# A change to a kernel

A Trainium2 kernel in raw Bass. Each change is traced through the code before it is run; then its result is given, and at the end why.

## The inputs

From the reference program:

~~~python
D_MODEL = 1024
BATCH = 1
SEQ = 512
DEPTH = 1
CHUNK = 64
D_MIX = D_MODEL
LRU_WIDTH = D_MIX // 4
LRU_HEADS = 4
LRU_HEAD_DIM = LRU_WIDTH // LRU_HEADS
CONV_WIDTH = 4
LRU_C = 8.0
FOX_WIDTH = D_MIX // 2
FOX_HEAD_DIM = 64
FOX_HEADS = FOX_WIDTH // FOX_HEAD_DIM
Q_BLOCK = 128
RWKV_WIDTH = D_MIX - LRU_WIDTH - FOX_WIDTH
RWKV_HEAD_DIM = 64
RWKV_HEADS = RWKV_WIDTH // RWKV_HEAD_DIM
DECAY_RANK = 32
AAA_RANK = 32
GATE_RANK = 64
N_GROUPS = 4
EXPERTS_PER_GROUP = 4
N_EXPERTS = N_GROUPS * EXPERTS_PER_GROUP
TOP_K = 2
D_EXPERT = 256
NORM_EPS = 1e-6
GN_EPS = 64e-5
LRU_COLS = 2 * LRU_WIDTH
FOX_COLS = 3 * FOX_WIDTH + FOX_HEADS
RWKV_COLS = 3 * RWKV_WIDTH + DECAY_RANK + AAA_RANK + GATE_RANK
D_IN = LRU_COLS + FOX_COLS + RWKV_COLS
DEPTH_2 = 2
CHUNK_2 = 128
RET_HEADS = 4
RET_QK_DIM = 128
RET_V_DIM = 256
RET_QK_WIDTH = RET_HEADS * RET_QK_DIM
RET_V_WIDTH = RET_HEADS * RET_V_DIM
GMLP_GROUPS = 4
GMLP_WIDTH = D_MODEL
GMLP_GROUP_DIM = GMLP_WIDTH // GMLP_GROUPS
def setup_inputs(seed=0):
    out = dict(first_inputs(seed))
    for name, value in second_inputs(seed + 1).items():
        if name != "x":
            out[name + "_2"] = value
    return out
def setup_inputs(seed=0):
    import zlib
    import numpy as np
    out = dict(_drawn_inputs(seed))
    spreads = {}
    factors = {'lru_ba': 8.0,
     'lru_bx': 8.0,
     'lru_norm_g': 3.165,
     'fox_qnorm_g': 3.039,
     'fox_knorm_g': 4.147,
     'fox_norm_g': 3.015,
     'rwkv_w2': 8.0,
     'rwkv_a0': 3.407,
     'rwkv_kk': 4.609,
     'rwkv_ka': 3.477,
     'rwkv_ln_g': 5.893,
     'rwkv_ln_b': 8.0,
     'norm2_g': 3.059,
     'router_gb': 3.899,
     'router_eb': 5.293,
     'b_ada_2': 3.19,
     'norm1_2': 8.0,
     'norm2_2': 6.185,
     'bs_gmlp_2': 4.513,
     'vnorm_gmlp_2': 28.388,
     'b_pool_2': 51.645,
     'pool_scale_2': 3.768,
     'final_norm_2': 7.975}
    for name, (base, spread) in spreads.items():
        noise = np.random.default_rng([zlib.crc32(name.encode()), seed]).standard_normal(out[name].shape)
        drawn = base * np.exp(spread * noise) if base else spread * noise
        out[name] = __import__('jax').numpy.asarray(drawn.astype(out[name].dtype))
    for name, factor in factors.items():
        out[name] = (out[name] * factor).astype(out[name].dtype)
    return out
~~~

## The kernel

This version passes the check below. Parts that the changes do not touch are left out, as marked.

~~~python
from contextlib import ExitStack, contextmanager
import concourse.bass as bass
import numpy as np
from concourse import mybir
F32 = mybir.dt.float32
F32R = mybir.dt.float32r
I32 = mybir.dt.int32
ALU = mybir.AluOpType
ACT = mybir.ActivationFunctionType
AX = mybir.AxisListType
P = 128
TOK = 512
TB = TOK // P
D = 1024
KT = D // P
SLAB_COLS = 256
SLAB = KT * SLAB_COLS
EPS = 1e-6
GN_EPS = 64e-5
IN1_PAIRS, OUT1_PAIRS = 6, 2
# ... lines 21 to 27 left out
LAYERS = 2
L_Q, L_K, L_V, L_G = 0, 1, 2, 4
L_VS, L_BR0, L_U, L_P, L_BR1 = 6, 8, 12, 14, 16
L_POOL, L_Y2 = 20, 22
L_WOUT, L_FF = 25, 27
# ... lines 33 to 40 left out
CH = 64
# ... lines 42 to 64 left out
INVERSE_LEVELS = 5
# ... lines 66 to 76 left out
class Steps:
    def __init__(self, eng, done):
        self.eng, self.done, self.n, self.own = eng, done, 0, 0
# ... lines 80 to 82 left out
    def __call__(self, ins, sem=None, value=None):
# ... lines 84 to 87 left out
        else:
            ins.then_inc(sem, 1)
            self.eng.wait_ge(sem, value)
    @contextmanager
    def loop(self, count, steps):
        base = self.n + self.own
        with self.eng.Fori(0, count) as i:
            self.n, self.own = base + i * steps, 0
            yield i
            assert self.own == steps, (self.own, steps)
        self.n, self.own = base + count * steps, 0
def build(nc, t):
    with ExitStack() as whole:
# ... lines 101 to 104 left out
        def sem(name):
            return whole.enter_context(nc.semaphore(name))
        lead = sb("lead", [P, 224])
        xT = sb("xT", [P, KT, TOK])
        h_hi = sb("h_hi", [P, KT, TOK], F32R)
        h_lo = sb("h_lo", [P, KT, TOK], F32R)
        raw = [sb(f"raw{j}", [P, SLAB]) for j in range(2)]
        w_hi = [sb(f"w_hi{j}", [P, SLAB], F32R) for j in range(2)]
        w_lo = [sb(f"w_lo{j}", [P, SLAB], F32R) for j in range(2)]
        T = sb("T", [P, 4, TOK])
        ident = sb("ident", [P, P])
# ... lines 116 to 120 left out
        raw_loaded = [sem(f"raw_loaded{j}") for j in range(2)]
        w_hi_ready = [sem(f"w_hi_ready{j}") for j in range(2)]
        w_lo_ready = [sem(f"w_lo_ready{j}") for j in range(2)]
        slab_done = [sem(f"slab_done{j}") for j in range(2)]
        slab_out = [sem(f"slab_out{j}") for j in range(2)]
        steps = {}
        loops_begun = sem("loops_begun")
        scalar_steps, vector_steps = sem("scalar_steps"), sem("vector_steps")
        x_loaded = [sem(f"x_loaded{n}") for n in range(4)]
        vec_loaded, out_stored = sem("vec_loaded"), sem("out_stored")
        ada_loaded = [sem(f"ada_loaded{n}") for n in range(ADA_RING)]
        ada_used, c_row_loaded, c_row_ready = sem("ada_used"), sem("c_row_loaded"), sem("c_row_ready")
# ... lines 133 to 138 stand in the diff
            return vec[rows, V1[name].start + i:V1[name].start + i + 1]
        def inner(eng, count):
            eng.sem_inc(loops_begun, 1)
            return eng.Fori(0, count)
        def split(act, m, j):
            act.wait_ge(raw_loaded[j], 16 * m + 16)
            if not isinstance(m, int) or m > 0:
                act.wait_ge(slab_done[j], m)
            act.copy(w_hi[j][:], raw[j][:]).then_inc(w_hi_ready[j], 1)
        def split_next(act, m, j):
            split(act, m + j, 1 - j)
        def remainder(pool, m, j):
# ... lines 151 to 156 stand in the diff
                pe.wait_ge(slab_out[j], m)
        def slab_rows(pe, m, j, hi, lo, ready=None):
            slab_starts(pe, m, j)
            for k in range(KT):
                if ready is not None:
                    pe.wait_ge(ready[0], ready[1] + k + 1)
                slab_piece(pe, j, k, hi, lo)
        def slab_piece(pe, j, k, hi, lo, at=None):
            for f in range(2):
                cols = slice(k * SLAB_COLS + f * P, k * SLAB_COLS + f * P + P)
                out = pd[(2 * j if at is None else at) + f][:]
                pe.matmul(out, w_hi[j][:, cols], hi[:, k], start=(k == 0), stop=False)
                pe.matmul(out, w_hi[j][:, cols], lo[:, k], start=False, stop=False)
                last = pe.matmul(out, w_lo[j][:, cols], hi[:, k], start=False, stop=(k == KT - 1))
            if k == KT - 1:
                last.then_inc(slab_done[j], 1)
# ... lines 173 to 186 left out
        def norm_squares(act, sq, parts):
            for n in parts:
                act.activation(sq[:, 2 * n:2 * n + 2], xT[:, 2 * n:2 * n + 2], ACT.Square).then_inc(norm_sq, 1)
# ... lines 190 to 193 left out
        def norm_roots(act, u):
            act.wait_ge(norm_sum, u + 1)
            act.activation(T[:, 0, 0:TB], px[0][:, 0:TB], ACT.Sqrt, bias=EPS, scale=1.0 / D).then_inc(norm_root, 1)
        def norm_hi_part(act, u, sq, shift):
            for k in range(KT):
                act.wait_ge(norm_val, 8 * u + k + 1)
# ... lines 200 to 248 left out
        def slabs_to_x_scalar(act, m, sq, u, rotated=False):
# ... lines 250 to 257 left out
            act.wait_ge(raw_loaded[1], 16 * (m + 2) + 16)
            act.wait_ge(half_done, u - 2)
# ... lines 260 to 269 stand in the diff
            for f, ready in ((0, (half_split, e + 1)), (1, (w_hi_ready[1], m + 1))):
                pool.wait_ge(*ready)
                ins = pool.tensor_tensor(by_half(w_lo[1], f), by_half(raw[1], f), by_half(w_hi[1], f).bitcast(F32),
                                         ALU.subtract)
            ins.then_inc(w_lo_ready[1], 1)
# ... lines 275 to 278 left out
        def norm_vector(dve, v, u, sq, gain, shift=None):
            spread_root(dve, u)
            for step in range(KT + 1):
                if step < KT:
                    dve.scalar_tensor_tensor(sq[:, step], xT[:, step], gain(step), px[3][:], ALU.mult,
                                             ALU.mult).then_inc(norm_val, 1)
# ... lines 285 to 296 left out
        W = over("W", w_hi[0], 0, [P, 2 * KT, TOK])
# ... lines 298 to 301 left out
        Y = sb("Y", [P, KT, TOK])
# ... lines 303 to 326 left out
        xc, lr, li, la, lb = (W[:, n:n + 2] for n in (0, 2, 4, 6, 8))
        lh = lr
        lru_sqr = W[:, 4:6]
        ln_c, ln_v = M[:, 32:34], M[:, 34:36]
# ... lines 331 to 337 stand in the diff
        probs, probsT = H[:, 12:16], M[:, 4:8]
# ... lines 339 to 352 left out
        def stage_sem(name):
            stage_sems.append(nc.alloc_semaphore(name=name))
            return stage_sems[-1]
        c_loaded = stage_sem("c_loaded")
        shifted, lora_in, lora_w, lora_a, lora_g = (stage_sem(n) for n in (
            "shifted", "lora_in", "lora_w", "lora_a", "lora_g"))
        dec_out, gate_a, gate_g = stage_sem("dec_out"), stage_sem("gate_a"), stage_sem("gate_g")
        kk_raw, kk_sq, kk_sum, kk_root = stage_sem("kk_raw"), stage_sem("kk_sq"), stage_sem("kk_sum"), stage_sem("kk_root")
        bonus_in, bonus_sum, cum_ready, prev_ready = (stage_sem(n) for n in (
            "bonus_in", "bonus_sum", "cum_ready", "prev_ready"))
        decays, scaled = stage_sem("decays"), stage_sem("scaled")
        tr_done, tr_out = stage_sem("tr_done"), stage_sem("tr_out")
        gram_done, gram_out, x0_out, x0_ready = (stage_sem(n) for n in (
            "gram_done", "gram_out", "x0_out", "x0_ready"))
        ct_ready, ct_x, ct_x_out, x_ct_x, x_next = (stage_sem(n) for n in (
            "ct_ready", "ct_x", "ct_x_out", "x_ct_x", "x_next"))
        seq_w, seq_w_out, seq_u, seq_u_out, seq_s, seq_s_out, seq_o, seq_o_out = (stage_sem(n) for n in (
            "seq_w", "seq_w_out", "seq_u", "seq_u_out", "seq_s", "seq_s_out", "seq_o", "seq_o_out"))
        ln_mean, ln_cen, ln_sq, ln_var, ln_root, y_rwkv = (stage_sem(n) for n in (
            "ln_mean", "ln_cen", "ln_sq", "ln_var", "ln_root", "y_rwkv"))
        lru_xc, lru_gates, lru_acts, lru_sqrt_in, lru_b, lru_val, lru_sq, lru_sum, lru_root, y_lru = (
            stage_sem(n) for n in ("lru_xc", "lru_gates", "lru_acts", "lru_sqrt_in", "lru_b", "lru_val",
                             "lru_sq", "lru_sum", "lru_root", "y_lru"))
        lru_gelu = stage_sem("lru_gelu")
        qk_inv, qk_spread = stage_sem("qk_inv"), stage_sem("qk_spread")
        qk_sq, qk_sum, qk_root, qk_ready, fl_soft, negc_ready = (stage_sem(n) for n in (
            "qk_sq", "qk_sum", "qk_root", "qk_ready", "fl_soft", "negc_ready"))
        sc_done, sc_max, sc_exp, sc_tr, sc_tr_out, sc_pv = (stage_sem(n) for n in (
            "sc_done", "sc_max", "sc_exp", "sc_tr", "sc_tr_out", "sc_pv"))
        fox_sq, fox_root, fox_scaled, fox_turned, y_fox, fl_in = (stage_sem(n) for n in (
            "fox_sq", "fox_root", "fox_scaled", "fox_turned", "y_fox", "fl_in"))
        qk_norm, sc_inv, o_out = (stage_sem(n) for n in ("qk_norm", "sc_inv", "o_out"))
        q_moved, qz_zero, c_row_first_loaded, c_row_first_ready = (stage_sem(n) for n in (
            "q_moved", "qz_zero", "c_row_first_loaded", "c_row_first_ready"))
# ... lines 387 to 393 stand in the diff
        turn_bank, spread_bank, out_bank = (px[1], pd[3]), (px[3], pd[0]), (px[3], pd[2])
# ... lines 395 to 399 left out
        def _(sp):
# ... lines 401 to 403 left out
            sp.dma_start(ident[:], t["ident"]).then_inc(vec_loaded, 16)
            sp.dma_start(vec[:, 0:V1_COLS], t["vec1"]).then_inc(vec_loaded, 16)
            for j in range(2):
                sp.dma_start(raw[j][:], t["slabs"][j]).then_inc(raw_loaded[j], 16)
# ... lines 408 to 414 left out
            for m in range(1, 3):
                for j in range(2):
                    sp.wait_ge(w_lo_ready[j], m)
                    sp.dma_start(raw[j][:], t["slabs"][2 * m + j]).then_inc(raw_loaded[j], 16)
# ... lines 419 to 421 left out
            with sp.Fori(3, IN1_PAIRS + 1) as m:
                for j in range(2):
                    sp.wait_ge(w_lo_ready[j], m)
                    sp.dma_start(raw[j][:], t["slabs"][bass.ds(2 * m + j, 1)]).then_inc(raw_loaded[j], 16)
# ... lines 426 to 431 left out
        def _(pool):
            pool.memset(fl[:], 0.0).then_inc(fl_in, 1)
            with pool.Fori(0, IN1_PAIRS) as m:
                for j in range(2):
                    remainder(pool, m, j)
# ... lines 437 to 442 stand in the diff
            pool.wait_ge(qz_ones, 1)
            pool.memset(H[0:1, 1:8:2], 1.0).then_inc(qz_ones, 1)
            pool.wait_ge(qz_ones, 2)
            remainder(pool, IN1_PAIRS, 0)
        @block.tensor
        def _(pe):
# ... lines 449 to 463 left out
            for n, (rows, done) in enumerate(((slice(0, 32), lora_w), (slice(32, 64), lora_a))):
# ... lines 465 to 467 left out
                last.then_inc(done, 1)
# ... lines 469 to 521 left out
            def first_product(n):
# ... lines 523 to 526 left out
                if n >= TB:
                    pe.wait_ge(x_next, n - TB + 1)
# ... lines 529 to 532 left out
            def second_products(n):
                b = n % TB
                pe.wait_ge(ct_x_out, n + 1)
                if n >= 2:
                    pe.wait_ge(x_next, n - 1)
# ... lines 538 to 559 left out
            def qk_sums(n):
                i = (n + 4) % 8
                pe.wait_ge(qk_sq, n + 1)
                pe.matmul(pd[0][0:16], halves[:, 16 - 2 * i:32 - 2 * i], sq_qk[n], start=(n == 0),
                          stop=(n == 7)).then_inc(qk_sum, 1)
            def lru_gate(n):
                name, j = ("lru_wa", "lru_wx")[n // 2], n % 2
                pe.wait_ge(lru_xc, j + 1)
                pe.matmul(gate_bank[n][:], cc(name)[:, j * P:(j + 1) * P], xc[:, j],
                          start=True, stop=True).then_inc(lru_gates, 1)
# ... lines 570 to 575 stand in the diff
                pe.matmul(spread_bank[p % 2][:], spread[:, n * P:(n + 1) * P], qk_rstd,
                          start=True, stop=True).then_inc(qk_spread, 1)
            def chunk_w(c):
                b, u = c // 2, c % 2
                rows, toks = slice(u * CH, (u + 1) * CH), slice(c * CH, (c + 1) * CH)
                pe.wait_ge(seq_s_out, c + 1)
                for j in range(2):
                    pe.matmul(seq_wu[rows, j * P:(j + 1) * P], QR[:, j, 0, toks], S_bd[c % 2][:, j * P:(j + 1) * P],
                              start=(j == 0), stop=False, skip_group_check=True)
                for h in range(HEADS):
                    last = pe.matmul(seq_wu[rows, h * CH:(h + 1) * CH], G[:, item(h, b), 256:384][:, rows],
                                     v_tok[:, b, h * CH:(h + 1) * CH], start=False, stop=(h == HEADS - 1),
                                     skip_group_check=True)
                last.then_inc(seq_w, 1)
            def out_cols(h):
                return slice((h // 2) * CH, (h // 2 + 1) * CH)
            def chunk_known(c):
                b, u = c // 2, c % 2
                rows = slice(u * CH, (u + 1) * CH)
                if c:
                    pe.wait_ge(seq_o_out, c)
                for j in range(2):
                    pe.matmul(seq_so[:, j * P:(j + 1) * P], k_tok[rows, b, j * P:(j + 1) * P],
                              v_tok[rows, b, j * P:(j + 1) * P], start=(j == 0), stop=False,
                              skip_group_check=True)
            def chunk_o(c):
                b, u = c // 2, c % 2
                rows, toks = slice(u * CH, (u + 1) * CH), slice(c * CH, (c + 1) * CH)
                pe.wait_ge(seq_s_out, c + 2)
                for j in range(2):
                    pe.matmul(seq_so[:, out_cols(2 * j)], S_bd[c % 2][:, j * P:(j + 1) * P], QR[:, j, 1, toks],
                              start=(j == 0), stop=False, skip_group_check=True)
                for h in range(HEADS):
                    pe.matmul(seq_so[64 * (h % 2):64 * (h % 2) + 64, out_cols(h)],
                              v_tok[:, b, h * CH:(h + 1) * CH], G[:, item(h, b), 384:512][:, rows],
                              start=False, stop=False, skip_group_check=True)
                for h in range(HEADS):
                    last = pe.matmul(seq_so[64 * (h % 2):64 * (h % 2) + 64, out_cols(h)],
                                     U_sb[:, h * CH:(h + 1) * CH], G[:, item(h, b), 128:256][:, rows],
                                     start=False, stop=(h == HEADS - 1), skip_group_check=True)
                last.then_inc(seq_o, 1)
            def chunk_u(c):
                b, u = c // 2, c % 2
                rows = slice(u * CH, (u + 1) * CH)
                pe.wait_ge(seq_w_out, c + 1)
                for h in range(HEADS):
                    last = pe.matmul(seq_wu[rows, 256 + h * CH:256 + (h + 1) * CH],
                                     XT[:, b, h * P:(h + 1) * P][:, rows],
                                     W_sb[:, h * CH:(h + 1) * CH], start=(h == 0), stop=(h == HEADS - 1),
                                     skip_group_check=True)
                last.then_inc(seq_u, 1)
            def chunk_s(c):
                b, u = c // 2, c % 2
                rows = slice(u * CH, (u + 1) * CH)
                pe.wait_ge(seq_u_out, c + 1)
                for j in range(2):
                    last = pe.matmul(seq_so[:, j * P:(j + 1) * P], b_tok[rows, b, j * P:(j + 1) * P],
# ... lines 633 to 666 stand in the diff
                for j in range(2):
                    pe.matmul((seq_wu, seq_so)[j][:], blk[:], OT[:, j], start=True, stop=True).then_inc(ln_mean, 1)
# ... lines 669 to 676 left out
            def lru_sums(j):
                pe.wait_ge(lru_sq, j + 1)
                for b in range(TB):
                    last = pe.matmul(seq_wu[:, b:b + 1], lru_sqr[:, j, b * P:(b + 1) * P], ones[:, 0:1],
                                     start=False, stop=(j == 1 and b == TB - 1), skip_group_check=True)
                if j == 1:
                    last.then_inc(lru_sum, 1)
# ... lines 684 to 699 left out
            def scores(n):
# ... lines 701 to 705 left out
                if n == 0:
                    pe.wait_ge(qz_ones, 2)
# ... lines 708 to 715 left out
                pe.matmul(out[:, keys - P:keys], ident[:], maskneg, start=False, stop=True).then_inc(sc_done, 1)
# ... lines 717 to 739 left out
            for n in range(len(UNITS) + 3):
# ... lines 741 to 749 left out
                if c < NCH:
                    chunk_u(c)
                    chunk_known(c)
                if n >= 3:
                    weigh(n - 3)
                if c < NCH:
                    chunk_s(c)
                if n == 6:
# ... lines 758 to 765 stand in the diff
                    spread_ln(n - 25)
# ... lines 767 to 774 left out
        def _(act):
# ... lines 776 to 857 left out
            def squares(n):
                if n < 4:
                    src = k_att[:, n]
                elif n < 6:
                    src = q_tmp[:, n - 4]
                else:
                    src = q_raw[:, n - 4]
                act.activation(sq_qk[n], src, ACT.Square).then_inc(qk_sq, 1)
            for n in range(TB * INVERSE_LEVELS):
# ... lines 867 to 869 left out
                act.copy(YS[:, n % 2], pd[n % 2][:]).then_inc(ct_x_out, 1)
# ... lines 871 to 888 left out
                if n == 5:
                    act.wait_ge(negc_ready, 1)
                    store_late(4, 0, lru_x)
                    split_next(act, 4, 1)
                if n == 10:
                    store_late(4, 1, lru_g)
# ... lines 895 to 902 stand in the diff
                        act.activation(gelu[:, j], lru_g[:, j], ACT.Gelu_apprx_tanh).then_inc(lru_gelu, 1)
            act.wait_ge(x_next, TB * INVERSE_LEVELS)
            store_late(5, 1, q_raw[:, 2:4])
            for j in range(2):
                act.wait_ge(slab_out[j], IN1_PAIRS)
            def gate(n):
                dst, bias = ((lr, "lru_ba"), (li, "lru_bx"))[n // 2]
                act.wait_ge(lru_gates, n + 1)
                act.activation(dst[:, n % 2], gate_bank[n][:], ACT.Sigmoid, bias=v1(bias, n % 2)).then_inc(lru_acts, 1)
            def per_head(p):
                n = SPREADS[p]
                act.wait_ge(qk_norm, p + 1)
                if n < 4:
# ... lines 916 to 918 left out
                    act.copy(qz(2 * n + 1)[64:128], q_raw[64:128, n]).then_inc(qk_ready, 1)
                else:
                    act.copy(kz(2 * n - 7), k_att[:, n - 4]).then_inc(qk_ready, 1)
            def lb_root(j):
                act.wait_ge(lru_sqrt_in, j + 1)
                act.activation(lb[:, j], lb[:, j], ACT.Sqrt, scale=2.0).then_inc(lru_b, 1)
            def decay(j):
                act.wait_ge(lru_acts, 2)
                act.activation(la[:, j], lr[:, j], ACT.Exp, scale=small[:, 18 + j:19 + j])
                act.activation(lb[:, j], lr[:, j], ACT.Tanh, scale=small[:, 16 + j:17 + j]).then_inc(lru_b, 1)
            def chunk_out(c):
# ... lines 930 to 945 stand in the diff
            for p in range(2, 8):
                per_head(p)
            def copy_turned(n):
# ... lines 949 to 952 left out
                act.copy(probsT[:, n % 4, 0:keys], turn_bank[n % 2][:, 0:keys]).then_inc(sc_tr_out, 1)
# ... lines 954 to 967 left out
            for n in range(len(UNITS) + 4):
# ... lines 969 to 977 left out
                if BESIDE + n <= NCH:
                    chunk_out(BESIDE + n - 1)
                if n == len(UNITS):
                    act.preload_act_table(ACT.Sqrt)
                if 2 <= n < len(UNITS) + 2:
# ... lines 983 to 1001 stand in the diff
                    act.activation(small[:, 64:68], small[:, 64:68], ACT.Sqrt, bias=EPS, scale=1.0 / 256)
                    act.activation(small[:, 68:84], small[:, 68:84], ACT.Sqrt, bias=GN_EPS,
                                   scale=1.0 / CH).then_inc(ln_root, 1)
                if n == 26:
                    act.wait_ge(y_lru, 2)
                    split_next(act, IN1_PAIRS - 1, 1)
            block_roots(2, 2)
        @block.vector
        def _(dve):
# ... lines 1011 to 1103 left out
            for n in range(TB * INVERSE_LEVELS):
# ... lines 1105 to 1113 left out
                if n == 15:
                    dve.wait_ge(slab_out[0], 5)
                    dve.wait_ge(slab_done[0], IN1_PAIRS)
# ... lines 1117 to 1119 left out
            dve.memset(W_sb, 0.0)
            dve.memset(U_sb, 0.0)
# ... lines 1122 to 1130 stand in the diff
                v(dve.tensor_scalar(lb_sum[:, j], lb[:, j], 1.0, None, ALU.add))
            def lb_over(j, u):
                v(dve.reciprocal(lb_sum[:, j, half[u]], lb_sum[:, j, half[u]]))
            def lb_product(j):
                v(dve.tensor_tensor(lb[:, j], lb[:, j], lb_sum[:, j], ALU.mult), lru_sqrt_in, j + 1)
            def qk_inverse(u):
                dve.wait_ge(qk_root, 1)
                ins = dve.reciprocal(qk_rstd[:, half[u]], qk_rstd[:, half[u]])
                if u == 0:
                    v(ins)
                else:
                    v(ins, qk_inv, 1)
            def normalise(p):
                n = SPREADS[p]
                dve.wait_ge(qk_spread, p + 1)
                to, gain = (q_raw[:, n], small[:, 30:31]) if n < 4 else (k_att[:, n - 4], v1("fox_kn"))
                v(dve.scalar_tensor_tensor(to, to, gain, spread_bank[p % 2][:], ALU.mult, ALU.mult), qk_norm, p + 1)
            def lru_input(j):
                dve.wait_ge(lru_acts, 3 + j)
                v(dve.tensor_tensor(li[:, j], li[:, j], xc[:, j], ALU.mult))
# ... lines 1151 to 1158 left out
            def chunk_w_out(c):
                rows = slice((c % 2) * CH, (c % 2 + 1) * CH)
                dve.wait_ge(seq_w, c + 1)
                v(dve.tensor_copy(W_sb[rows], seq_wu[rows, 0:256]), seq_w_out, c + 1)
            def chunk_u_out(c):
                rows = slice((c % 2) * CH, (c % 2 + 1) * CH)
                dve.wait_ge(seq_u, c + 1)
                if c:
                    dve.wait_ge(seq_o, c)
                v(dve.tensor_copy(U_sb[rows], seq_wu[rows, 256:512]), seq_u_out, c + 1)
                for j in range(2):
                    last = dve.tensor_scalar(S_old[:, j * P:(j + 1) * P], S_bd[c % 2][:, j * P:(j + 1) * P],
                                             d_end[:, j, c:c + 1], None, ALU.mult)
                v(last)
            def chunk_s_out(c):
                dve.wait_ge(seq_s, c + 1)
                for j in range(2):
                    for u in range(2):
                        head, cols = slice(64 * u, 64 * u + 64), slice(j * P + 64 * u, j * P + 64 * u + 64)
                        last = dve.scalar_tensor_tensor(S_bd[(c + 1) % 2][head, cols], seq_so[head, cols],
# ... lines 1179 to 1200 stand in the diff
                  ln_cen, j + 1)
            def rwkv_out(j):
# ... lines 1203 to 1217 left out
            for n in range(len(UNITS) + 1):
# ... lines 1219 to 1232 left out
                        dve.wait_ge(o_out, p - 3)
                    v(dve.reciprocal(small[:, 40 + p % 4:41 + p % 4], small[:, 36 + p % 4:37 + p % 4]), sc_inv, p + 1)
# ... lines 1235 to 1260 stand in the diff
                    block_inverses(0, 2)
                    dve.wait_ge(ln_root, 1)
# ... lines 1263 to 1286 left out
        O = Y
# ... lines 1288 to 1387 left out
        def add_to_x(dve, v, m, j, tile, gate=None, half=None):
# ... lines 1389 to 1407 left out
        def _(sp):
# ... lines 1409 to 1474 left out
            for j in range(2):
                sp.wait_ge(w_lo_ready[j], PAIRS)
                sp.dma_start(raw[j][:], t["slabs"][2 * PAIRS + j]).then_inc(raw_loaded[j], 16)
        @block.gpsimd
        def _(pool):
# ... lines 1480 to 1486 left out
            for l in range(LAYERS):
                L = LAYERS_AT + LAYER_PAIRS * l
                remainder(pool, L, 0)
                if l:
# ... lines 1491 to 1497 stand in the diff
                remainder_halves(pool, L + L_FF, 2 * l)
                with pool.Fori(L + L_FF + 1, L + LAYER_PAIRS) as m:
                    for j in range(2):
                        remainder(pool, m, j)
            remainder(pool, PAIRS, 0)
            remainder_halves(pool, PAIRS, 2 * LAYERS - 1)
        @block.tensor
        def _(pe):
            router_w = vec[:, V1["router_w"]].rearrange("p (k n) -> p k n", k=KT)
            blocks = [slice(b * P, (b + 1) * P) for b in range(TB)]
            def logit_piece(k):
                pe.wait_ge(norm_val, KT + k + 1)
# ... lines 1510 to 1598 left out
            def gate_up(x, part):
                i = x // PER_GROUP
                hi, lo = hidden_in(i)
# ... lines 1602 to 1628 left out
            def down(x):
# ... lines 1630 to 1636 left out
                for kt in range(2):
                    hi, lo = hidT_hi[x % 2][:, kt * P:(kt + 1) * P], hidT_lo[x % 2][:, kt * P:(kt + 1) * P]
# ... lines 1639 to 1671 left out
            for f in range(KT):
                put_back(f, TB - 1).then_inc(back_done, 1)
# ... lines 1674 to 1680 stand in the diff
                    for n in range(4):
                        slab_rows(pe, L + at + n // 2, n % 2, hi, lo, ready if n == 0 else None)
                def branch(at, y_at):
                    with inner(pe, 4) as i:
                        slab_rows(pe, L + at + i, 0, h_hi, h_lo)
# ... lines 1686 to 1758 left out
                def pool_slab(n):
# ... lines 1760 to 1763 left out
                    for gi in range(2):
                        for et in range(2):
                            out = (pd if gi == 0 else px)[2 * j + et][:]
                            for kt in range(2):
                                cols = slice((2 * gi + kt) * SLAB_COLS + et * P,
# ... lines 1769 to 1771 left out
                                pe.matmul(out, w_hi[j][:, cols], y_hi[:, k], start=(kt == 0), stop=False)
                                pe.matmul(out, w_hi[j][:, cols], y_lo[:, k], start=False, stop=False)
# ... lines 1774 to 1782 stand in the diff
                slab_rows(pe, L + L_Y2 + 1, 1, y_hi, y_lo)
                for j in range(2):
                    slab_rows(pe, L + L_Y2 + 2, j, y_hi, y_lo)
                slabs_to_x(pe, L + L_WOUT, h_hi, h_lo, (y_ready, yb + Y_MG), 3 + 2 * l, O, 4 * l + 4)
# ... lines 1787 to 1802 left out
        def _(act):
            a = steps["scalar"].again(act)
            round_scalar(act, Y, 0)
            def square_pair(n):
                act.wait_ge(slab_out[n % 2], IN1_PAIRS + n // 2 + 1)
                if n == 3:
                    act.wait_ge(norm_added, 1)
                act.activation(sq_pairs[n], xT[:, 2 * n:2 * n + 2], ACT.Square).then_inc(norm_sq, 1)
# ... lines 1811 to 1847 left out
            for x in range(EXPERT_STEPS + 1):
                if x:
# ... lines 1850 to 1852 left out
                    act.copy(hidT_hi[(x - 1) % 2], px[(x - 1) % 2][:, 0:256]).then_inc(moe_hT_hi, 1)
# ... lines 1854 to 1859 left out
                if x == EXPERT_STEPS - 1:
                    act.wait_ge(moe_acc, STAIRS - 1)
                    act.wait_ge(blk_lo, STAIRS - 1)
                    for b in range(TB - 1):
                        act.copy(acc_hi[:, b * D:(b + 1) * D], acc[:, b * D:(b + 1) * D]).then_inc(y_blk_hi, 1)
# ... lines 1865 to 1879 left out
                if x % PER_GROUP in (1, 2) and i < STAIRS:
# ... lines 1881 to 1886 left out
                    act.copy(sorted_blk[i % 2][:, half], src).then_inc((blk_hi, blk_lo)[half], 1)
            act.wait_ge(moe_acc, STAIRS)
            act.copy(acc_hi[:, 3 * D:4 * D], acc[:, 3 * D:4 * D]).then_inc(y_blk_hi, 1)
            for n in range(3):
                act.wait_ge(moe_x, 2 * n + 2)
                norm_squares(act, O, [n])
# ... lines 1893 to 1895 left out
                split(act, LAYERS_AT, j)
# ... lines 1897 to 1903 stand in the diff
                act.wait_ge(lay_ready, l + 1)
                act.dma_start(pos.bitcast(I32), t["positions"].partition_broadcast(P)).then_inc(tables_loaded, 16)
                act.dma_start(MG[:, 2:4], t["decays"]).then_inc(tables_loaded, 16)
                norm_hi_part(act, 2 + 2 * l, O, lambda k: lv_(MOD + k))
# ... lines 1908 to 1934 left out
                def round_value(k, yo, vo):
                    act.wait_ge(y_val, vb + vo + k + 1)
                    act.copy(y_hi[:, k], O[:, k]).then_inc(y_hi_ready, 1)
# ... lines 1938 to 2012 left out
                m = L + L_POOL
                split_next(act, m, 0)
# ... lines 2015 to 2021 stand in the diff
                        ins = act.activation(O[:, 2 * i + f], pd[f][:], ACT.Sigmoid)
                    ins.then_inc(slab_out[0], 1)
                def pool_out(n):
# ... lines 2025 to 2032 left out
                    for k in range(4):
                        act.wait_ge(y_val, vb + VAL_POUT + 4 * n + k + 1)
                        act.copy(y_hi[:, 4 * n + k], T[:, k]).then_inc(y_hi_ready, 1)
                def round_merged(i):
                    act.wait_ge(branch_part, 8 * l + 4 + i + 1)
                    for k in (2 * i, 2 * i + 1):
                        act.copy(h_hi[:, k], MG[:, k]).then_inc(y_hi_ready, 1)
# ... lines 2040 to 2055 left out
                def up_down(q, last_group=False):
# ... lines 2057 to 2060 left out
                    if last_group:
                        slabs_to_x_scalar(act, at + 2, O, 4 + 2 * l, rotated=True)
                    else:
                        for n in range(4):
                            split(act, at + 3 + n // 2, n % 2)
                with inner(act, FF_GROUPS - 1) as q:
# ... lines 2067 to 2076 stand in the diff
            round_vector(dve, Y, 0)
            def turned_rest(k):
                dve.wait_ge(norm_hi, KT + k + 1)
                dve.tensor_tensor(ht_lo[:, :, k * P:(k + 1) * P], px[2 + k % 2][:].rearrange("p (b n) -> p b n", b=TB),
                                  ht_hi[:, :, k * P:(k + 1) * P].bitcast(F32), ALU.subtract).then_inc(h_ready, 1)
            for n in range(4):
                dve.wait_ge(x_loaded[n], 32)
                add_to_x(dve, v, IN1_PAIRS + n // 2, n % 2, 4 * (n // 2))
                for k in (2 * n, 2 * n + 1):
                    dve.tensor_scalar(MG[:, k], xT[:, k], v1("norm2", k), None, ALU.mult).then_inc(norm_val, 1)
# ... lines 2087 to 2192 left out
            for x in range(EXPERT_STEPS + 1):
                if x:
                    dve.wait_ge(moe_hT_hi, x)
                    dve.tensor_tensor(hidT_lo[(x - 1) % 2], px[(x - 1) % 2][:, 0:256],
                                      hidT_hi[(x - 1) % 2].bitcast(F32), ALU.subtract).then_inc(moe_hT_lo, 1)
# ... lines 2198 to 2206 left out
                if x == EXPERT_STEPS - 1:
                    for b in range(TB - 1):
                        dve.wait_ge(y_blk_hi, b + 1)
                        dve.tensor_tensor(acc_lo[:, b * D:(b + 1) * D], acc[:, b * D:(b + 1) * D],
                                          acc_hi[:, b * D:(b + 1) * D].bitcast(F32), ALU.subtract).then_inc(y_blk_lo, 1)
# ... lines 2212 to 2228 left out
            dve.tensor_tensor(acc_lo[:, 3 * D:4 * D], acc[:, 3 * D:4 * D], acc_hi[:, 3 * D:4 * D].bitcast(F32),
                              ALU.subtract).then_inc(y_blk_lo, 1)
            banks = [px[0], px[2], px[3], pd[0], pd[1], px[1], pd[2], pd[3]]
            for f in range(KT):
                dve.wait_ge(back_done, f + 1)
                dve.tensor_tensor(xT[:, f], banks[f][:], xT[:, f], ALU.add).then_inc(moe_x, 1)
# ... lines 2235 to 2241 stand in the diff
                dve.tensor_copy(lay[:, 0:V2_COLS], v2[:, bass.ds(l, 1)])
                v(dve.tensor_tensor(lay[:, MOD:MOD + ADA_FIRST], b_ada[:, bass.ds(ADA_COLS * l, ADA_FIRST)],
# ... lines 2244 to 2246 left out
                norm_vector(dve, v, 2 + 2 * l, O, lambda k: lv_(GAIN + k), lambda k: lv_(MOD + k))
# ... lines 2248 to 2276 left out
                def remainders(tiles, y_at, lo=y_lo, hi=y_hi, src=O):
                    for k in tiles:
                        dve.wait_ge(y_hi_ready, y_at + k + 1)
                        dve.tensor_tensor(lo[:, k], src[:, k], hi[:, k].bitcast(F32),
                                          ALU.subtract).then_inc(y_ready, 1)
# ... lines 2282 to 2437 left out
    before, upto = (same & (s < q)).astype(np.float32), (same & (s <= q)).astype(np.float32)
# ... lines 2439 to 2467 left out
LAYER_VECTOR_STEPS = 60
def lay_out(inputs):
# ... lines 2470 to 2485 left out
    for l in range(LAYERS):
# ... lines 2487 to 2490 left out
        gate = [slabs_of(w[:, 6144 + D * n:6144 + D * (n + 1)]) for n in range(3)]
# ... lines 2492 to 2567 left out
~~~

## The check

Each version is built for the chip and then run in the instruction-level simulator with its race detector on. The run must end, and the outputs must be finite and agree with the reference within bounds. A version can fail by a data race, a semaphore race, a deadlock, NaN or inf, wrong values, a read of memory that it has not written, or a refusal by the build. The simulator fills memory that was never written with NaN and refuses most reads of bytes that still belong to an earlier tile. The race detector takes semaphore waits and drains, with what follows from them, as order. Queue order serves between TensorE's matmuls and transposes, except in the row-tile case below; on another engine it does not order a compute instruction's write after an earlier compute instruction's read, whatever the distance. It also counts as data races, when nothing orders them, two engines on one PSUM bank and 32-partition quadrant, reads included; two matmuls from different row tiles of one tiling mode into one bank and quadrant; and two Pool instructions in which different Q7 cores both read or both write the same 16 partitions, the cores being counted from each operand's start partition. A wait on an engine's compute instruction covers its earlier compute instructions. Most reads of SBUF or PSUM bytes last written under another tensor's name are refused, padding included.

## Change 1, to the kernel above

~~~diff
--- before.py
+++ after.py
@@ -133,6 +133,7 @@
         norm_sq, norm_sum, norm_root = sem("norm_sq"), sem("norm_sum"), sem("norm_root")
         norm_added, norm_inv, norm_spread = sem("norm_added"), sem("norm_inv"), sem("norm_spread")
         half_done, half_out, half_sq, half_split = (sem(n) for n in ("half_done", "half_out", "half_sq", "half_split"))
+        front_hi, front_lo = sem("front_hi"), sem("front_lo")
         norm_val, norm_hi, h_ready = sem("norm_val"), sem("norm_hi"), sem("h_ready")
         y_val, y_hi_ready, y_ready = sem("y_val"), sem("y_hi_ready"), sem("y_ready")
         def v1(name, i=0, rows=slice(0, P)):
@@ -151,6 +152,23 @@
             pool.wait_ge(w_hi_ready[j], m + 1)
             pool.tensor_tensor(w_lo[j][:], raw[j][:], w_hi[j][:].bitcast(F32),
                                ALU.subtract).then_inc(w_lo_ready[j], 1)
+        FRONT = (slice(0, SLAB // 2), slice(SLAB // 2, SLAB))
+        def split_front(act, m, e):
+            act.wait_ge(raw_loaded[0], 16 * m + 16)
+            act.copy(w_hi[0][:, FRONT[0]], raw[0][:, FRONT[0]]).then_inc(front_hi, 1)
+            act.copy(w_hi[0][:, FRONT[1]], raw[0][:, FRONT[1]]).then_inc(w_hi_ready[0], 1)
+        def remainder_front(pool, m, e):
+            for u, ready, done in ((0, (front_hi, e), front_lo), (1, (w_hi_ready[0], m + 1), w_lo_ready[0])):
+                pool.wait_ge(*ready)
+                pool.tensor_tensor(w_lo[0][:, FRONT[u]], raw[0][:, FRONT[u]], w_hi[0][:, FRONT[u]].bitcast(F32),
+                                   ALU.subtract).then_inc(done, 1)
+        def slab_rows_front(pe, m, e, hi, lo):
+            pe.wait_ge(front_lo, e)
+            pe.wait_ge(slab_out[0], m)
+            for k in range(KT):
+                if k == KT // 2:
+                    pe.wait_ge(w_lo_ready[0], m + 1)
+                slab_piece(pe, 0, k, hi, lo)
         def slab_starts(pe, m, j):
             pe.wait_ge(w_lo_ready[j], m + 1)
             if not isinstance(m, int) or m > 0:
@@ -260,10 +278,11 @@
             act.copy(by_half(w_hi[1], 0), by_half(raw[1], 0)).then_inc(half_split, 1)
             act.wait_ge(half_out, u - 2)
             act.activation(sq[:, 6], xT[:, 6], ACT.Square).then_inc(half_sq, 1)
+            act.preload_act_table(ACT.Sqrt)
             act.wait_ge(slab_out[1], m + 2)
             act.activation(sq[:, 7], xT[:, 7], ACT.Square).then_inc(norm_sq, 1)
+            norm_roots(act, u)
             act.copy(by_half(w_hi[1], 1), by_half(raw[1], 1)).then_inc(w_hi_ready[1], 1)
-            norm_roots(act, u)
         def by_half(buffer, f):
             return buffer[:].rearrange("p (k f n) -> p k f n", k=KT, f=2)[:, :, f]
         def remainder_halves(pool, m, e):
@@ -331,7 +350,7 @@
         q_raw, q_tmp = H[:, 8:12], T[:, 2:4]
         v_att, k_att = xT[:, 0:4], xT[:, 4:8]
         o_tok, o_sq = [M[:, n] for n in (0, 1, 8, 9)], T[:, 2]
-        sq_qk = [W[:, n] for n in (8, 9, 10, 11, 12, 13, 14, 15)]
+        sq_qk = [W[:, n] for n in (8, 9, 10, 11, 2, 3, 12, 13)]
         qk_rstd = T[0:16, 3]
         spread = W[0:16, 10:12].rearrange("p a n -> p (a n)")
         fl_a, fl_b = M[0:8, 0], M[0:8, 1]
@@ -387,7 +406,7 @@
         ada_first_loaded = [stage_sem(f"ada_first_loaded{n}") for n in range(ADA_FIRST // 4)]
         sums_out, lru_spread, ln_spread = (stage_sem(n) for n in ("sums_out", "lru_spread", "ln_spread"))
         gate_row = [stage_sem(f"gate_row{n}") for n in range(4)]
-        qz_ones = stage_sem("qz_ones")
+        qz_ones, spread_ready = stage_sem("qz_ones"), stage_sem("spread_ready")
         UNITS = [(h, qb) for qb in (3, 2, 1, 0) for h in range(8)]
         BESIDE = 3
         SPREADS = (0, 4, 1, 5, 2, 6, 3, 7)
@@ -437,6 +456,9 @@
             pool.wait_ge(slab_done[1], IN1_PAIRS)
             pool.wait_ge(slab_out[0], IN1_PAIRS)
             pool.tensor_copy(q_raw[:, 0:2], q_tmp).then_inc(q_moved, 1)
+            pool.wait_ge(qk_sum, 4)
+            pool.tensor_copy(spread.rearrange("p (h n) -> p h n", n=CH),
+                             ident[0:16, 0:16].unsqueeze(2).to_broadcast([16, 16, CH])).then_inc(spread_ready, 1)
             pool.memset(H[:, 0:8], 0.0).then_inc(qz_zero, 1)
             pool.wait_ge(qz_zero, 1)
             pool.memset(H[64:65, 0:8:2], 1.0).then_inc(qz_ones, 1)
@@ -570,6 +592,7 @@
             def qk_spreads(p):
                 n = SPREADS[p]
                 if p == 0:
+                    pe.wait_ge(spread_ready, 1)
                     pe.wait_ge(qk_inv, 1)
                 if p >= 2:
                     pe.wait_ge(qk_norm, p - 1)
@@ -633,34 +656,36 @@
                                      U_sb[rows, j * P:(j + 1) * P], start=False, stop=(j == 1),
                                      skip_group_check=True)
                 last.then_inc(seq_s, 1)
-            for n in range(4):
+            for n in range(6):
                 qk_sums(n)
+            pe.wait_ge(x_next, TB * INVERSE_LEVELS)
+            chunk_w(0)
+            qk_sums(6)
+            qk_sums(7)
+            chunk_u(0)
+            chunk_known(0)
             lru_gate(0)
-            pe.wait_ge(x_next, TB * INVERSE_LEVELS)
-            for c in range(BESIDE):
-                chunk_w(c)
-                if c:
-                    chunk_o(c - 1)
-                if c == 0:
-                    pe.wait_ge(slab_out[1], IN1_PAIRS)
-                    lru_gate(1)
-                    lru_gate(2)
-                if c == 1:
-                    lru_gate(3)
-                if c == 2:
-                    qk_spreads(2)
-                    qk_spreads(3)
-                chunk_u(c)
-                chunk_known(c)
-                if c == 0:
-                    for n in range(4, 8):
-                        qk_sums(n)
-                else:
-                    qk_spreads(4 * c - 4)
-                    qk_spreads(4 * c - 3)
-                chunk_s(c)
-            qk_spreads(6)
-            qk_spreads(7)
+            chunk_s(0)
+            pe.wait_ge(slab_out[1], IN1_PAIRS)
+            lru_gate(1)
+            chunk_w(1)
+            chunk_o(0)
+            lru_gate(2)
+            chunk_u(1)
+            chunk_known(1)
+            lru_gate(3)
+            chunk_s(1)
+            qk_spreads(0)
+            qk_spreads(1)
+            chunk_w(2)
+            chunk_o(1)
+            qk_spreads(2)
+            chunk_u(2)
+            chunk_known(2)
+            qk_spreads(3)
+            chunk_s(2)
+            for p in range(4, 8):
+                qk_spreads(p)
             def seq_means():
                 pe.wait_ge(seq_s_out, NCH + 1)
                 pe.wait_ge(seq_o_out, NCH)
@@ -758,8 +783,8 @@
                     seq_means()
                 if n in (11, 12):
                     ln_sums(n - 11)
-                if n in (18, 19):
-                    lru_sums(n - 18)
+                if n in (13, 14):
+                    lru_sums(n - 13)
                 if n == 24:
                     spread_lru()
                 if n in (25, 26):
@@ -895,8 +920,12 @@
                     split_next(act, 5, 0)
                 if n == 15:
                     store_late(5, 0, q_tmp)
-                if 16 <= n:
+                if 16 <= n < 18:
                     squares(n - 16)
+                if n >= 18:
+                    act.wait_ge(slab_out[0], IN1_PAIRS)
+                    squares(2 * n - 34)
+                    squares(2 * n - 33)
                 if n == 17:
                     act.wait_ge(slab_out[1], IN1_PAIRS - 1)
                     for j in range(2):
@@ -930,16 +959,19 @@
                 act.wait_ge(seq_o, c + 1)
                 act.copy(OT[:, :, c * CH:(c + 1) * CH], seq_so[:, 0:2 * CH].rearrange(
                     "p (a b) -> p a b", a=2)).then_inc(seq_o_out, 1)
-            for n in range(4, 8):
+            for n in range(6, 8):
                 squares(n)
             act.preload_act_table(ACT.Sqrt)
             act.wait_ge(qk_sum, 8)
             act.wait_ge(q_moved, 1)
             act.activation(qk_rstd, pd[0][0:16], ACT.Sqrt, bias=EPS, scale=1.0 / 64).then_inc(qk_root, 1)
-            for n in range(3):
+            for n in range(2):
                 gate(n)
             chunk_out(0)
+            gate(2)
             gate(3)
+            for j in range(2):
+                decay(j)
             for p in range(2):
                 per_head(p)
             chunk_out(1)
@@ -983,19 +1015,17 @@
                     copy_turned(n - 2)
                 if n >= 4:
                     weighted_out(n - 4)
-                if n in (1, 2):
-                    decay(n - 1)
                 if n in (8, 9):
                     act.wait_ge(ln_cen, n - 7)
                     act.activation(ln_v[:, n - 8], ln_c[:, n - 8], ACT.Square).then_inc(ln_sq, 1)
-                if n == 13:
+                if n == 4:
                     lb_root(0)
                     lb_root(1)
                     act.preload_act_table(ACT.Exp)
-                if n == 17:
-                    for j in range(2):
-                        act.wait_ge(lru_val, j + 1)
-                        act.activation(lru_sqr[:, j], lh[:, j], ACT.Square).then_inc(lru_sq, 1)
+                if n in (10, 12):
+                    j = (n - 10) // 2
+                    act.wait_ge(lru_val, j + 1)
+                    act.activation(lru_sqr[:, j], lh[:, j], ACT.Square).then_inc(lru_sq, 1)
                 if n == 21:
                     block_roots(0, 2)
                     act.wait_ge(sums_out, 1)
@@ -1122,9 +1152,6 @@
             dve.memset(S_old, 0.0)
             dve.memset(S_bd[1], 0.0)
             v(dve.memset(S_bd[0], 0.0), seq_s_out, 1)
-            dve.wait_ge(qk_sum, 4)
-            v(dve.tensor_copy(spread.rearrange("p (h n) -> p h n", n=CH),
-                              ident[0:16, 0:16].unsqueeze(2).to_broadcast([16, 16, CH])))
             half = [slice(0, TOK // 2), slice(TOK // 2, TOK)]
             def lb_one(j):
                 dve.wait_ge(lru_b, j + 1)
@@ -1179,22 +1206,25 @@
                                                         d_end[head, j, c:c + 1], S_old[head, cols],
                                                         ALU.mult, ALU.add)
                 v(last, seq_s_out, c + 2)
-            for c in range(BESIDE):
-                chunk_w_out(c)
-                if c == 1:
-                    qk_inverse(1)
-                if c == 2:
-                    normalise(2)
-                    normalise(3)
-                chunk_u_out(c)
-                if c >= 1:
-                    normalise(4 * c - 4)
-                    normalise(4 * c - 3)
-                chunk_s_out(c)
-                if c == 0:
-                    qk_inverse(0)
-            normalise(6)
-            normalise(7)
+            chunk_w_out(0)
+            qk_inverse(0)
+            chunk_u_out(0)
+            qk_inverse(1)
+            chunk_s_out(0)
+            chunk_w_out(1)
+            chunk_u_out(1)
+            chunk_s_out(1)
+            normalise(0)
+            normalise(1)
+            chunk_w_out(2)
+            normalise(2)
+            chunk_u_out(2)
+            normalise(3)
+            chunk_s_out(2)
+            for p in range(4, 8):
+                normalise(p)
+            lb_one(0)
+            lb_one(1)
             def ln_centre(j):
                 dve.wait_ge(ln_mean, j + 1)
                 v(dve.scalar_tensor_tensor(ln_c[:, j], (seq_wu, seq_so)[j][:], -1.0 / CH, OT[:, j], ALU.mult, ALU.add),
@@ -1235,26 +1265,25 @@
                 if c < NCH:
                     chunk_u_out(c)
                     chunk_s_out(c)
-                if n in (5, 6):
-                    lb_one(n - 5)
+                if n < 4:
+                    lb_over(n // 2, n % 2)
+                if n in (1, 3):
+                    lb_product(n // 2)
+                if n in (4, 5):
+                    lru_input(n - 4)
                 if n in (6, 7):
                     ln_centre(n - 6)
-                if 7 <= n < 11:
-                    lb_over((n - 7) // 2, (n - 7) % 2)
-                if n in (11, 12):
-                    lb_product(n - 11)
-                if n in (12, 13):
-                    lru_input(n - 12)
-                if n == 14:
+                if n == 8:
                     lru_scale(0)
                     lru_scan(0)
-                if n == 15:
+                if n == 9:
                     lru_times(0)
                     lru_scale(1)
-                if n == 16:
+                if n == 10:
                     lru_scan(1)
+                if n == 11:
                     lru_times(1)
-                if n == 20:
+                if n == 15:
                     dve.wait_ge(lru_sum, 1)
                     v(dve.tensor_copy(small[:, 64:84], seq_wu[:, 0:20]), sums_out, 1)
                 if n == 22:
@@ -1491,7 +1520,13 @@
                     remainder_halves(pool, L, 2 * l - 1)
                 else:
                     remainder(pool, L, 1)
-                with pool.Fori(L + 1, L + L_FF) as m:
+                with pool.Fori(L + 1, L + L_POOL + 1) as m:
+                    for j in range(2):
+                        remainder(pool, m, j)
+                for n in (1, 2):
+                    remainder_front(pool, L + L_POOL + n, 2 * l + n)
+                    remainder(pool, L + L_POOL + n, 1)
+                with pool.Fori(L + L_POOL + 3, L + L_FF) as m:
                     for j in range(2):
                         remainder(pool, m, j)
                 remainder(pool, L + L_FF, 0)
@@ -1674,7 +1709,7 @@
             pe.wait_ge(moe_x, 1)
             norm_tensor(pe, 2, O)
             spread_inverse(pe, 2)
-            with pe.Fori(0, LAYERS) as l:
+            for l in range(LAYERS):
                 L = LAYERS_AT + LAYER_PAIRS * l
                 yb = Y_LAYERS + Y_PER_LAYER * l
                 def rows(at, hi, lo, ready=None):
@@ -1774,9 +1809,12 @@
                                 last = pe.matmul(out, w_lo[j][:, cols], y_hi[:, k], start=False, stop=(kt == 1))
                     last.then_inc(slab_done[j], 1)
                 for n in range(2):
-                    slab_rows(pe, L + L_POOL + n, 0, h_hi, h_lo)
+                    if n:
+                        slab_rows_front(pe, L + L_POOL + n, 2 * l + 1, h_hi, h_lo)
+                    else:
+                        slab_rows(pe, L + L_POOL + n, 0, h_hi, h_lo)
                     pool_slab(n)
-                slab_rows(pe, L + L_Y2, 0, h_hi, h_lo)
+                slab_rows_front(pe, L + L_Y2, 2 * l + 2, h_hi, h_lo)
                 pe.wait_ge(y_ready, yb + Y_POUT + KT)
                 slab_rows(pe, L + L_Y2, 1, y_hi, y_lo)
                 slab_rows(pe, L + L_Y2 + 1, 0, h_hi, h_lo)
@@ -1897,7 +1935,7 @@
             act.wait_ge(moe_x, KT)
             norm_squares(act, O, [3])
             norm_roots(act, 2)
-            with a.loop(LAYERS, TB) as l:
+            for l in range(LAYERS):
                 L = LAYERS_AT + LAYER_PAIRS * l
                 yb = Y_LAYERS + Y_PER_LAYER * l
                 vb = VAL_LAYERS + VAL_PER_LAYER * l
@@ -2015,7 +2053,10 @@
                 round_scalar(act, O, yb + Y_PIN)
                 def late_gate(i):
                     act.wait_ge(slab_done[0], m + i + 1)
-                    split_next(act, m + i, 1)
+                    if i < 2:
+                        split_front(act, m + i + 1, 2 * l + i + 1)
+                    else:
+                        split_next(act, m + i, 1)
                     if i < 2:
                         act.wait_ge(y_ready, yb + Y_PIN + 2 * i + 2)
                     for f in range(2):
@@ -2067,10 +2108,10 @@
                     up_down(q)
                 up_down(FF_GROUPS - 1, True)
             u = 2 + 2 * LAYERS
-            for i in range(2):
-                act.wait_ge(norm_val, 8 * u + 4 * i + 4)
-                act.dma_start(t["out"][:, 4 * i:4 * i + 4], O[:, 4 * i:4 * i + 4]).then_inc(out_stored, 16)
-            act.wait_ge(out_stored, 32)
+            for i in range(4):
+                act.wait_ge(norm_val, 8 * u + 2 * i + 2)
+                act.dma_start(t["out"][:, 2 * i:2 * i + 2], O[:, 2 * i:2 * i + 2]).then_inc(out_stored, 16)
+            act.wait_ge(out_stored, 64)
         @block.vector
         def _(dve):
             v = steps["vector"].again(dve)
@@ -2235,7 +2276,7 @@
             dve.wait_ge(stage2_loaded, 32)
             dve.wait_ge(moe_x, KT)
             sgn = v1("sign")
-            with v.loop(LAYERS, LAYER_VECTOR_STEPS) as l:
+            for l in range(LAYERS):
                 L = LAYERS_AT + LAYER_PAIRS * l
                 yb = Y_LAYERS + Y_PER_LAYER * l
                 vb = VAL_LAYERS + VAL_PER_LAYER * l
~~~

### Trace

1. The hunks in order.
 - New semaphores `front_hi`, `front_lo`, and helpers `split_front`, `remainder_front`, `slab_rows_front` on halves of slab buffer 0.
 - `slabs_to_x_scalar`: a Sqrt preload, and `norm_roots` ahead of the second half copy.
 - `sq_qk[4..7]` moves from W 12 to 15 to W 2, 3, 12, 13.
 - `spread` is written by Pool, with `spread_ready`, instead of by Vector.
 - PE, ACT and DVE have the first three chunks, gates and spreads reordered.
 - `decay`, `lb_*`, `lru_*`, the LRU squares and `lru_sums` move earlier.
 - Pool's slab loop is cut around pairs L+21 and L+22.
 - The layer loops on PE, ACT and DVE become Python loops.
 - The output leaves in four DMAs.

2. Front half counts. With L_POOL=20, `late_gate(0)` calls `split_front(act, L+21, 2l+1)` and `late_gate(1)` uses L+22 and 2l+2. Pool uses n=1, 2 with `2 * l + n`, and PE uses `2 * l + 1` and `2 * l + 2`. For l=0 the values are 1, 2; for l=1 they are 3, 4. `front_hi` and `front_lo` each rise by one per such slab, so all three engines agree.

3. Could `split_front` overwrite a slab still being read? It lacks the `slab_done` wait of `split`, but `late_gate` begins with `act.wait_ge(slab_done[0], m + i + 1)`, the same value. Pool's write to `w_lo[0]` follows `front_hi`, hence that wait. SLAB is 2048, so half 0 is columns 0 to 1023, which are k=0 to 3 at 256 columns each. PE waits for `w_lo_ready[0]` at k=4. `w_hi_ready[0]` and `w_lo_ready[0]` still rise once per slab, so SP's reload of `raw[0]` follows both halves. This closes.

4. Pool coverage: the first loop runs L+1 to L+20, the two explicit pairs are L+21 and L+22, and the second loop runs L+23 to L+L_FF-1. No pair is skipped or repeated, and j=0 precedes j=1 throughout.

5. `norm_roots` before the second half copy: does PE's norm sum need `w_hi_ready[1]`? The sum needs `norm_sq`, which the Square of `sq[:, 7]` has already raised. Nothing printed makes the sum wait for the next slab, and the copy still follows `act.wait_ge(slab_out[1], m + 2)`. The half order for Pool is unchanged.

6. Squares. The loop has 20 trips: n=16, 17 give squares 0, 1; n=18 gives 2, 3; n=19 gives 4, 5; afterwards 6, 7. Squares 4, 5 read `q_tmp`, stored at n=15, and now wait for `slab_out[0]` of 6. W 0 to 3 lies over `w_hi[0]`, W 12 to 15 over `w_lo[1]`, by 2048 columns per buffer. Pair 5's slab 0 has been consumed once its output is stored. W 2, 3 is also `lr`: does `gate(0)` write it before PE has read squares 4, 5? It waits for `lru_gates` 1, issued on PE after `qk_sums(7)`, so the matmuls are complete. Squares 6, 7 follow the wait on both `slab_out` counts.

7. `spread` is W 10, 11, rows 0 to 15, over `sq_qk[2]` and `[3]`. Pool waits for `qk_sum` 4, so `qk_sums(0..3)` have read them and ACT's writes precede those reads. `ident` was loaded long before, and PE's own use of it stands behind the wait. Pool copies SBUF to SBUF from partition 0; the neighbouring copy and memset also start at 0, so the same core serves rows 0 to 15. The Trainium skill's GPSIMD page warns that Pool instructions do not order different cores; here the shared partitions stay with one core, and the memset at 64 waits for `qz_zero`. PE waits for `spread_ready`.

8. Deadlock in the new order? PE: `qk_sums(0..5)`, `x_next` 20, `chunk_w(0)`, `qk_sums(6, 7)`, `chunk_u(0)`. DVE: `chunk_w_out(0)`, then `qk_inverse(0)` waiting for `qk_root`. ACT raises that after `qk_sum` 8 and `q_moved`, neither needing `chunk_u`. `chunk_known(1)` needs `seq_o_out` 1: ACT reaches `chunk_out(0)` after gates 0, 1, both issued before `chunk_o(0)`. Gates 2, 3 follow on both engines. `chunk_known(2)` needs `chunk_out(1)`, behind `per_head(0, 1)`, hence `normalise(0, 1)`, hence spreads 0, 1, which PE issues before `chunk_w(2)`. No cycle.

9. Banks: spreads use px[3] and pd[0]; pd[0] held the qk sums, read before `qk_root`, which `qk_inv` follows. The definition of `gate_bank` is left out; `lru_gate(1)` keeps its `slab_out[1]` wait, with `lru_gate(2)` after it.

10. LRU aliasing. `decay` writes la in W 6, 7 and lb in W 8, 9. W 8, 9 held squares 0, 1, read before `qk_sum` 8. `decay` waits for `lru_acts` 2 and raises `lru_b` to 1, 2, matching `lb_one`; `lb_root` raises 3, 4. The products come in DVE trips 1 and 3, and ACT's roots in trip 4. `lru_sqr` shares bytes with `li`: the square at ACT trip 10 waits for `lru_val` 1, after `lru_scan(0)` on DVE; trip 12 waits for 2, from DVE trip 11. `lb_sum` is now written before the attention loop; its placement is left out, so no clash can be shown.

11. `lru_sums` at trips 13, 14 follow `ln_sums` at 11, 12 in `seq_wu`, so `start=False` still adds to the group begun there. `lru_sq` 2 comes from ACT trip 12. DVE's copy at trip 15 waits for `lru_sum`, which covers the earlier sums; PE trip 14 needs nothing from DVE trip 15.

12. Unrolled layers: `Steps` simply accumulates `own`, and `m` becomes an int above zero, so each guarded wait remains. One vector step fewer does no harm because the count is the object's own.

13. Output: `norm_val` at 8u+2, 4, 6, 8 covers `O` tiles 0-1, 2-3, 4-5, 6-7. Four DMAs raise `out_stored` by 64, the value awaited.

14. Weighing: the riskiest new access is ACT's write of squares 4, 5 into W 2, 3, closed by the slab-0 wait before and by `lru_gates` after. The earlier life of `lb_sum` and the hidden gate banks leave some doubt. No printed line gives a fault; a pass is forecast.

Verdict before the run: it passes the check (chance of passing: 77 in 100).

### Result

The version passed the check. It also gave the right result on a Trainium2 chip.

## Why change 1 passed

A near version failed with a data race:

~~~text
RaceCondition: Single-core race (core 0)
READ(sb_W_50) without proper synchronization with prior op WRITE(sb_W_50) which is Activation instruction #114, but this READ is only synchronized with Activation instructions through #113.
Prior Instruction I-2338 : ACT Activation out=[dt.float32@sb_W_50_set+5632:[[8192, 128], [1, 512]]] in=[dt.float32@sb_xT_set+3584:[[4096, 128], [1, 512]], 0, 1, 0] func=ActivationFunctionType.Square  update:S[qk_sq]++1
[cut]
~~~

From that version to this one:

~~~diff
--- before.py
+++ after.py
@@ -921,9 +921,10 @@
                 if n == 15:
                     store_late(5, 0, q_tmp)
-                if 16 <= n:
+                if 16 <= n < 18:
                     squares(n - 16)
                 if n >= 18:
                     act.wait_ge(slab_out[0], IN1_PAIRS)
-                    squares(n - 14)
+                    squares(2 * n - 34)
+                    squares(2 * n - 33)
                 if n == 17:
                     act.wait_ge(slab_out[1], IN1_PAIRS - 1)
~~~

The delicate place is the order of ACT's squares. By the code, `qk_sums(n)` knows only a count: `pe.wait_ge(qk_sq, n + 1)`. It then reads `sq_qk[n]`, so ACT must issue `squares` in ascending n.

The last two trips run `squares(2 * n - 34)` and `squares(2 * n - 33)`: 2, 3 at n = 18 and 4, 5 at n = 19. With 0, 1 before and 6, 7 after, the order is 0 to 7, and each count covers its tile.

The near version ran `squares(n - 16)` from n = 16 on and added `squares(n - 14)` from 18. The order was 0, 1, 2, 4, 3, 5. The fourth increment came from square 4, while `qk_sums(3)` needs square 3, the fifth.

The message fits. The write at offset 5632 is 11 × 512, so W 11, which is `sq_qk[3]`. Its input at 3584 is xT tile 7, which is `k_att[:, 3]`. The read is synchronised only through #113, one short of #114. The message does not name the reader; it is likely the matmul of `qk_sums(3)`.

The kernel before the change ran 0 to 3 in the loop and 4 to 7 after it, in order.

The trace in hindsight. The forecast was right. Step 6 comes nearest to the deciding point: it lists the squares as 0, 1, then 2, 3, then 4, 5, then 6, 7, which recounts correctly. It does not set that order against `pe.wait_ge(qk_sq, n + 1)`, so the risk that broke the near version is only half closed. Step 14 named another access, W 2 and 3, as the riskiest.

Steps 9 and 10 left `gate_bank` and `lb_sum` open because their definitions are not printed; the clean run found no conflict there. Step 12 rested partly on the unprinted body of `Steps`, and step 10 partly on the unprinted LRU helpers.

To carry over. When a change reorders producers that share one counting semaphore, list the new issue order and check that the k-th increment comes from the tile which the k-th wait goes on to read.
